# A change to a kernel

A Trainium2 kernel in raw Bass. Each change is traced through the code before it is run; then its result is given, and at the end why.

## The inputs

From the reference program:

~~~python
D_MODEL = 1024
BATCH = 1
SEQ = 1024
DEPTH = 2
GRID_W = 64
CTX_LEN = 256
HEAD_DIM = 64
ATT_WIDTH = D_MODEL // 2
ATT_HEADS = ATT_WIDTH // HEAD_DIM
LRU_WIDTH = D_MODEL // 2
LRU_BLOCKS = 8
LRU_BLOCK = LRU_WIDTH // LRU_BLOCKS
LRU_CONV = 4
LRU_PAD = (2, 1)
LRU_C = 8.0
IN_WIDTH_EVEN = 3 * ATT_WIDTH + 2 * LRU_WIDTH
WIN_ROWS_MAX = 8
WIN_COLS = 16
Q_ROWS = 2
SC_WIDTH = D_MODEL
SC_CONV = 3
SC_PAD = (1, 1)
FFN_HIDDEN = ((8 * D_MODEL + 3 * 256 - 1) // (3 * 256)) * 256
N_EVEN = (DEPTH + 1) // 2
N_ODD = DEPTH // 2
EPS = 1e-6
kernel_name = "hybrid_na_rglru_shortconv_dit"
_drawn_inputs = setup_inputs
def setup_inputs(seed: int = 0) -> dict:
    key = jax.random.key(seed)
    ks = iter(jax.random.split(key, 32))
    D = D_MODEL
    f32 = jnp.float32
    def nrm(shape, s):
        return s * jax.random.normal(next(ks), shape, f32)
    u = jax.random.uniform(next(ks), (N_EVEN, 2, LRU_WIDTH), f32, minval=0.9, maxval=0.999)
    p = u ** (1.0 / LRU_C)
    lam = jnp.log(p) - jnp.log1p(-p)
    return {
        "x": nrm((BATCH, SEQ, D), 1.0),
        "c": nrm((BATCH, D), 1.0),
        "ctx": nrm((BATCH, CTX_LEN, D), 1.0),
        "c_ctx": nrm((D,), 1.0),
        "mod_w": nrm((DEPTH, D, 6 * D), D ** -0.5),
        "mod_b": nrm((DEPTH, 6 * D), 0.02),
        "norm1_g": 1.0 + nrm((DEPTH, D), 0.05),
        "norm2_g": 1.0 + nrm((DEPTH, D), 0.05),
        "ffn_w_gu": nrm((DEPTH, D, 2 * FFN_HIDDEN), D ** -0.5),
        "ffn_w_down": nrm((DEPTH, FFN_HIDDEN, D), FFN_HIDDEN ** -0.5),
        "e_w_in": nrm((N_EVEN, D, IN_WIDTH_EVEN), D ** -0.5),
        "e_w_out": nrm((N_EVEN, ATT_WIDTH + LRU_WIDTH, D), (ATT_WIDTH + LRU_WIDTH) ** -0.5),
        "e_conv_w": nrm((N_EVEN, LRU_CONV, LRU_WIDTH), LRU_CONV ** -0.5),
        "e_conv_b": nrm((N_EVEN, LRU_WIDTH), 0.02),
        "e_lru_wr": nrm((N_EVEN, 2, LRU_BLOCKS, LRU_BLOCK, LRU_BLOCK), LRU_BLOCK ** -0.5),
        "e_lru_br": nrm((N_EVEN, 2, LRU_WIDTH), 0.02),
        "e_lru_wi": nrm((N_EVEN, 2, LRU_BLOCKS, LRU_BLOCK, LRU_BLOCK), LRU_BLOCK ** -0.5),
        "e_lru_bi": nrm((N_EVEN, 2, LRU_WIDTH), 0.02),
        "e_lru_lam": lam,
        "e_rpb": nrm((N_EVEN, ATT_HEADS, 2 * WIN_ROWS_MAX - 1, 2 * WIN_COLS - 1), 0.1),
        "o_w_in": nrm((N_ODD, D, 3 * SC_WIDTH), D ** -0.5),
        "o_conv_w": nrm((N_ODD, SC_CONV, SC_WIDTH), SC_CONV ** -0.5),
        "o_w_out": nrm((N_ODD, SC_WIDTH, D), SC_WIDTH ** -0.5),
        "final_g": 1.0 + nrm((D,), 0.05),
    }
def setup_inputs(seed=0):
    import zlib
    import numpy as np
    out = dict(_drawn_inputs(seed))
    spreads = {}
    factors = {'norm2_g': 2.744, 'e_lru_br': 8.0, 'e_lru_bi': 8.0, 'e_rpb': 8.0}
    for name, (base, spread) in spreads.items():
        noise = np.random.default_rng([zlib.crc32(name.encode()), seed]).standard_normal(out[name].shape)
        drawn = base * np.exp(spread * noise) if base else spread * noise
        out[name] = jnp.asarray(drawn.astype(out[name].dtype))
    for name, factor in factors.items():
        out[name] = (out[name] * factor).astype(out[name].dtype)
    return out
~~~

## The kernel

This version passes the check below. Parts that the changes do not touch are left out, as marked.

~~~python
from contextlib import ExitStack
import concourse.bass as bass
from concourse import mybir
ALU = mybir.AluOpType
ACT = mybir.ActivationFunctionType
AX_X = mybir.AxisListType.X
F32 = mybir.dt.float32
F32R = mybir.dt.float32r
P = 128
EPS = 1e-6
FAR = 1e30
GRID = 64
HALF = 512
UNIT = 1024
class Steps:
    def __init__(self, eng, sem):
        self.eng, self.sem, self.n, self.base = eng, sem, 0, 0
    def run(self, ins):
        ins.then_inc(self.sem, 1)
        self.n += 1
        self.eng.wait_ge(self.sem, self.base + self.n)
# ... lines 22 to 26 left out
def backbone(nc, t):
    x, context, out = t["x"], t["ctx"], t["out"]
    _, SEQ, D = x.shape
    CTX = context.shape[1]
    FT = D // P
    TT = SEQ // P
    CT = CTX // P
    KEYS = CTX + SEQ
    LT = t["e_conv_b"].shape[1] // P
    HID = t["ffn_w_down"].shape[1]
    ROUNDS = HID // (2 * P)
    _, HEADS, NR, NC = t["e_rpb"].shape
# ... lines 39 to 42 left out
    with es:
# ... lines 44 to 55 left out
        v_spill = nc.dram_tensor("v_spill", (P, TT + CT, LT * P), F32, kind="Internal").ap()
# ... lines 57 to 60 left out
        v_raw = at(25, "v_raw", [P, TT + CT, P])
# ... lines 62 to 70 left out
        x_rms = at(0, "x_rms", [P, FT, SEQ])
        act_hi = keep("act_hi", [P, FT, SEQ], F32R)
# ... lines 73 to 77 left out
        ident = keep("ident", [P, P])
        ones = keep("ones", [P, P])
# ... lines 80 to 84 left out
        gains = keep("gains", [P, 5, FT])
# ... lines 86 to 92 left out
        x_std = keep("x_std", [P, 3, TT + CT])
# ... lines 94 to 100 left out
        scaled = at(56, "scaled", [P, 3, HALF])
        x_in = at(32, "x_in", [P, TT + CT, D])
        ctx_t = at(72, "ctx_t", [P, FT, CTX])
        mod_row = at(83, "mod_row", [2, 2, UNIT])
        x_sq = at(92, "x_sq", [P, D])
        x_diag = at(32, "x_diag", [P, TT + CT, P])
# ... lines 107 to 135 left out
        ctx_hi = at(80, "ctx_hi", [P, FT, CTX], F32R)
        ctx_lo = at(88, "ctx_lo", [P, FT, CTX], F32R)
# ... lines 138 to 149 left out
        v_st = [at(80.5, "v_even", [P, 2, TT + CT, P], F32R), at(90.5, "v_odd", [P, 2, TT + CT, P], F32R)]
# ... lines 151 to 154 left out
        bank = es.enter_context(nc.psum_tensor("bank", [P, 8, HALF], F32))
# ... lines 156 to 167 left out
        s_par, s_ident, s_turn, s_par_t = sem("par_landed"), sem("ident_made"), sem("x_turned"), sem("par_turned")
        s_cond, s_param = sem("cond_ready"), sem("par_placed")
        s_x = [sem(f"x_landed{j}") for j in range(TT + CT)]
        s_xp, s_xsq, s_xstd, s_xinv = sem("x_placed"), sem("x_squared"), sem("x_rms_ready"), sem("x_inverse_ready")
        s_xm, s_xma = sem("x_modulated_by_dve"), sem("x_modulated_by_act")
# ... lines 173 to 181 left out
        s_sq, s_sum, s_ss, s_sqrt, s_rstd = sem("squared"), sem("summed"), sem("sumsq_in_psum"), sem("rms_ready"), sem("diag_ready")
        s_bc, s_scal, s_nhi, s_norm = sem("rstd_spread"), sem("scaled_ready"), sem("normed_hi"), sem("norm_done")
# ... lines 184 to 208 left out
        s_gu, s_silu, s_hidf = sem("gate_up_done"), sem("silu_ready"), sem("hidden_ready")
        s_hidh, s_hid = sem("hidden_hi"), sem("hidden_split")
        s_sg, s_cg, s_t = sem("short_done"), sem("cg_ready"), sem("t_ready")
        s_zf, s_zh, s_z = sem("z_ready"), sem("z_hi_ready"), sem("z_split")
        s_tz, s_gdiag = sem("t_pads_zero"), sem("gain_diag_ready")
        s_fscale, s_fturn, s_store = sem("fin_scale_ready"), sem("fin_turned"), (sem("stored0"), sem("stored1"))
        s_fra, s_frd = sem("fin_row_by_act"), sem("fin_row_by_dve")
        s_dve, s_act = sem("dve_step"), sem("exp_ready")
        s_alone = sem("waits_alone")
        def alone(eng):
            eng.sem_inc(s_alone, 1)
        NORMS = ([(h, 0, HALF, 0, mods, SH1), (h, 1, HALF, 0, mods, SH1), (ctx_t, 0, CTX, 1, mods_ctx, SH1)]
                 + [(h, a, HALF, 2, mods, SH2) for a in (0, 1)]
                 + [(h, a, HALF, 3, mods, MODS + SH1) for a in (0, 1)]
                 + [(h, a, HALF, 4, mods, MODS + SH2) for a in (0, 1)]
                 + [(h, a, HALF, None, None, None) for a in (0, 1)])
        N_X, N_CTX, N_F0, N_S, N_F1, N_END = 0, 2, 3, 5, 7, 9
# ... lines 226 to 232 stand in the diff
            return lo[0] * GRID, lo[0] != lo[1]
        V_TILES = TT + CT
        V_ORDER = list(range(TT, V_TILES)) + list(range(TT))
        STEPS = TT * HEADS
        BLOCKS = STEPS // 4
        LABELS = 6
        def slots(b):
            first, count = window(b)[0] // P, 4 + window(b)[1]
            labels = [c if b < 4 else TT - 1 - c for c in range(first, first + count)]
            return {slot_of(n): r for r, n in enumerate(labels)}
        def slot_of(n):
            return {LABELS - 1: 0, LABELS - 2: 6}.get(n, n)
        def spans(half):
            out_ = []
            for n in (1, 2, 3, 0, 4, 5):
                c = n if half == 0 else TT - 1 - n
                at_ = [i for i in range(4) for f, wide in (window(4 * half + i),) if f // P <= c < f // P + 4 + wide]
                out_.append((slot_of(n), c, at_[0], at_[-1] + 1))
            return out_[:3] + [(4 + x, TT + x, 0, 4) for x in range(CT)] + out_[3:]
# ... lines 252 to 274 left out
        def _(sp):
            w_in, w_out = t["e_w_in"][0], t["e_w_out"][0]
            AW = LT * P
            def load_unit(u, parity, src):
# ... lines 279 to 283 left out
                if len(src.shape) == 3:
                    dst = dst.rearrange("p (k m) -> p k m", k=src.shape[1])
                sp.dma_start(dst, src).then_inc(s_raw[parity], 16)
# ... lines 287 to 289 left out
            for src in (t["norm1_g"].rearrange("l (r c) -> (l r) c", c=P),
# ... lines 291 to 300 left out
                sp.dma_start(par_rows[r:r + src.shape[0], :], src).then_inc(s_par, 16)
                r += src.shape[0]
# ... lines 303 to 324 left out
            def load_mod(ring, layer, which, n, k):
# ... lines 326 to 328 left out
                sp.dma_start(ring[:, k % 2, :], mod_w[layer, bass.ds(which, 1), k].rearrange("a p n -> p (a n)")).then_inc(s_mu[k % 2], 16)
# ... lines 330 to 393 left out
            sp.wait_ge(s_v, CT)
# ... lines 395 to 448 left out
        def _(pool):
            steps = Steps(pool, s_bstep)
            steps.run(nc.gpsimd.memset(ident[:], 0.0))
            nc.gpsimd.affine_select(out=ident[:], in_=ident[:], compare_op=ALU.not_equal, fill=1.0, base=0,
# ... lines 453 to 455 left out
            nc.gpsimd.memset(ones[:], 1.0).then_inc(s_ident, 1)
# ... lines 457 to 461 left out
            def split(u, slot, parity, free=None):
# ... lines 463 to 466 left out
                nc.gpsimd.tensor_tensor(w_hi, raw[:, parity, :], ones[:, 0:1].to_broadcast([P, UNIT]),
                                        ALU.mult).then_inc(s_hi, 1)
                pool.wait_ge(s_hi, u + 1)
                nc.gpsimd.tensor_tensor(w_lo, raw[:, parity, :], w_hi, ALU.subtract).then_inc(s_split, 1)
# ... lines 471 to 478 left out
            pool.wait_ge(s_norm, 8 * (N_CTX + 1))
# ... lines 480 to 492 left out
            def preset_bias():
                pool.wait_ge(s_v, CT)
                steps.run(nc.gpsimd.memset(bias_t[:, :, EDGE:MID0], 0.0))
                steps.run(nc.gpsimd.memset(bias_t[:, :, MID0 + 9 * GRID:MID0 + 10 * GRID], FAR))
                steps.run(nc.gpsimd.memset(bias_t[0:64, :, MID0 + 8 * GRID:MID0 + 9 * GRID], FAR))
                nc.gpsimd.memset(bias_t[64:P, :, MID0:MID0 + GRID], FAR).then_inc(s_preset, 1)
                pool.wait_ge(s_preset, 1)
            def high(dst, src, n):
                return nc.gpsimd.tensor_tensor(dst, src, ones[:, 0:1].to_broadcast([P, n]), ALU.mult)
            def split_head(head, part):
# ... lines 503 to 512 left out
                nc.gpsimd.tensor_tensor(k_lo[:, slot, :], k_from[:], k_hi[:, slot, :], ALU.subtract).then_inc(s_hstep, 1)
                pool.wait_ge(s_hstep, 3 * head + 3)
                nc.gpsimd.tensor_tensor(q_st[64:P, slot, :], q_from[64:P, :], q_st[64:P, slot, :], ALU.subtract).then_inc(s_hd, 1)
                pool.wait_ge(s_hd, head + 1)
            def split_values(pair):
# ... lines 518 to 522 left out
                for hh in range(2):
                    steps.run(nc.gpsimd.tensor_tensor(v_st[hh][:, slot, :, own[hh]], v_raw[:, :, own[hh]],
                                                      ones[:, 0:64].rearrange("p (a c) -> p a c", a=1).to_broadcast([P, V_TILES, 64]), ALU.mult))
                for hh in range(2):
                    nc.gpsimd.tensor_tensor(v_st[hh][:, slot, :, own[1 - hh]], v_raw[:, :, own[hh]],
                                            v_st[hh][:, slot, :, own[hh]], ALU.subtract).then_inc(s_vp, 1)
# ... lines 529 to 535 left out
            def y_low(g):
                pool.wait_ge(s_yh, g + 1)
                nc.gpsimd.tensor_tensor(act_lo[block_of(g)], y_f[block_of(g)], act_hi[block_of(g)], ALU.subtract).then_inc(s_yl, 1)
                pool.wait_ge(s_yl, g + 1)
            def lru_low(j):
                pool.wait_ge(s_ylh, j + 1)
                nc.gpsimd.tensor_tensor(act_lo[:, LT + j, :], r_f[:, j, :], act_hi[:, LT + j, :], ALU.subtract).then_inc(s_yll, 1)
                pool.wait_ge(s_yll, j + 1)
            def out_weight(j):
# ... lines 545 to 551 left out
                nc.gpsimd.tensor_tensor(w_hi, raw[:, j % 2, :], ones[:, 0:1].to_broadcast([P, UNIT]),
# ... lines 553 to 556 left out
            def out_weight_low(j):
# ... lines 558 to 560 left out
                nc.gpsimd.tensor_tensor(w_lo, raw[:, j % 2, :], w_hi, ALU.subtract).then_inc(s_split, 1)
# ... lines 562 to 610 left out
        def _(pe):
            def product(dst, w, x_hi, x_lo, first, last):
# ... lines 613 to 615 left out
                return pe.matmul(dst, w_hi, x_lo, start=False, stop=last)
            def columns(dst, slot, a_hi, a_lo, sl, norm=None):
                w_hi, w_lo = w_slot(slot)
                for k in range(FT):
                    if norm is not None:
                        pe.wait_ge(s_norm, 8 * norm + k + 1)
                    w = (w_hi[:, k * P:(k + 1) * P], w_lo[:, k * P:(k + 1) * P])
                    mm = product(dst, w, a_hi[:, k, sl], a_lo[:, k, sl], k == 0, k == FT - 1)
                return mm
            def norm_sum(n):
                pe.wait_ge(s_sum, 8 * (n - N_F0 + 1))
                for j in range(NORMS[n][2] // P):
                    mm = pe.matmul(bank[:, 7, j:j + 1], sumsq[:, j * P:(j + 1) * P], ones[:, 0:1], start=True, stop=True)
                mm.then_inc(s_ss, 1)
            def norm_spread(n):
                pe.wait_ge(s_rstd, n - N_F0 + 2)
                for j in range(NORMS[n][2] // P):
                    mm = pe.matmul(bank[:, SPREAD[n], j * P:(j + 1) * P], ones[:, :], diag[:, j, :], start=True, stop=True)
                mm.then_inc(s_bc, 1)
            def mod_totals(n, acc):
                pe.wait_ge(s_macc, 8 * n + 10)
                for m in range(FT):
                    mm = pe.matmul(bank[:, 7, m:m + 1], acc[:, m * P:(m + 1) * P], ones[:, 0:1], start=True, stop=True)
                mm.then_inc(s_mfin, 1)
# ... lines 640 to 643 left out
                    if idx == 0 or idx >= turn:
                        pe.wait_ge(s_hup, n0 + max(idx - turn, 0) + (3 if idx else 2))
                    group(half, m, bank[:, 4 + idx % turn, :]).then_inc(s_out, 1)
                    if mod is not None and idx == 12:
                        mod_totals(mod, mod_acc_f)
                    if norm is not None and idx == 9:
                        norm_sum(norm)
                    if norm is not None and norm != N_END and idx == 11:
                        norm_spread(norm)
                if norm is not None and norm != N_END:
                    norm_sum(norm + 1)
            pe.sem_inc(s_mfin, 1)
            def first_mod(u):
                c, k = divmod(u, FT)
                pe.wait_ge(s_mod[u % 8], 16 * (u // 8 + 1))
                for a in range(2):
# ... lines 660 to 665 stand in the diff
                    pe.wait_ge(s_modrow_d, 1)
                    pe.wait_ge(s_modset, 2)
                for m in range(FT):
                    mm = pe.transpose(bank[:, 3, 2 * (c * FT + m):2 * (c * FT + m) + 2], mod_row[:, c, m * P:(m + 1) * P],
                                      ident[0:2, 0:2])
# ... lines 671 to 677 stand in the diff
                pe.wait_ge(s_x[tt], 16)
                if tt >= 2:
                    pe.wait_ge(s_xp, tt - 1)
                for f in range(FT):
# ... lines 682 to 703 stand in the diff
                for g, (unit, part) in enumerate(GROUPS):
                    if part == 0:
                        pe.wait_ge(s_split, 4 * i + unit + 1)
                    pe.wait_ge(s_projev, 10 * i + g + 1)
                    if part == 2:
                        mm = columns(bank[:, g % 5, 0:CTX], unit, ctx_hi, ctx_lo, slice(0, CTX), N_CTX)
                    else:
                        mm = columns(bank[:, g % 5, :], unit, act_hi, act_lo, slice(part * HALF, (part + 1) * HALF), part)
                    mm.then_inc(s_proj, 1)
                    if i and g == 6:
                        pe.wait_ge(s_gatev, 12 * i + 3)
                        mod_totals(i - 1, mod_acc_p)
            def gates(i):
                pe.wait_ge(s_conv, i + 2)
                pe.wait_ge(s_gw, i * 128 + 128)
                if i:
# ... lines 720 to 730 left out
            for n, tt in enumerate(V_ORDER):
                if n >= 4:
                    pe.wait_ge(s_vev, n - 3)
                a_hi, a_lo, c0 = (act_hi, act_lo, tt * P) if tt < TT else (ctx_hi, ctx_lo, (tt - TT) * P)
                for k in range(FT):
# ... lines 736 to 739 left out
                    mm = product(bank[:, n % 4, :], (a_hi[:, k, c0:c0 + P], a_lo[:, k, c0:c0 + P]),
                                 w_hi[:, sl], w_lo[:, sl], k == 0, k == FT - 1)
                mm.then_inc(s_v, 1)
# ... lines 743 to 746 left out
            def scores(s):
# ... lines 748 to 758 left out
                for dst, src, n in parts:
                    out_ = bank_f[:, dst:dst + n]
                    pe.matmul(out_, q, k_hi[:, hd % 2, src:src + n], start=True, stop=False)
                    mm = pe.matmul(out_, q, k_lo[:, hd % 2, src:src + n], start=False, stop=True)
                mm.then_inc(s_sc, 1)
            def turn_probs(s):
                p, of, (win, ctx0) = probs[s % 3], slots(s % TT), parts_of(s)
                tiles = {4 + x: ctx0 + x * P for x in range(CT)}
# ... lines 767 to 770 left out
                for n in sorted(tiles):
                    mm = pe.transpose(bank[:, 2 + 2 * (s % 2) + n // 4, n % 4 * P:(n % 4 + 1) * P], p[:, tiles[n]:tiles[n] + P], ident[:])
                mm.then_inc(s_pt, 1)
            def inverse_spread(g):
# ... lines 775 to 777 left out
                for j in range(4):
                    mm = pe.transpose(bank[:, 7, j * P:(j + 1) * P], inv[:, 4 * g + j:4 * g + j + 1].to_broadcast([P, P]), ident[:])
                mm.then_inc(s_spread, 1)
            def values(g, part):
# ... lines 782 to 788 left out
                for n in range(3 * part, min(3 * part + 3, len(every))):
                    to, tile, i0, i1 = every[n]
                    w, out_ = v_st[hd % 2][:, hd // 2 % 2, tile, :], bank[:, 6, i0 * P:i1 * P]
                    pe.matmul(out_, w, pt_hi[buf][:, i0:i1, to, :], start=n == 0, stop=False)
                    mm = pe.matmul(out_, w, pt_lo[buf][:, i0:i1, to, :], start=False, stop=n == len(every) - 1)
                if part == 2:
                    mm.then_inc(s_pv, 1)
            def project_out(half, m, dst, ks=None):
# ... lines 797 to 801 left out
                for k in order if ks is None else ks:
# ... lines 803 to 805 left out
                    mm = product(dst, w, act_hi[:, k, sl], act_lo[:, k, sl], k == LT, k == LT - 1)
                return mm
# ... lines 808 to 825 left out
            def ffn_round(layer, i, u0, norm_in, norm_out=None, mod=None, first=False):
                q0 = 4 * ROUNDS * layer
                for q in range(4):
                    half, tile = divmod(q, 2)
                    pe.wait_ge(s_hidf, 4 * i + (q0 + q + 1))
                    for a in range(2):
                        if half == 0:
                            pe.wait_ge(s_split, 6 * i + (u0 + 2 * tile + a + 1))
                        columns(bank[:, 2 * tile + a, :], 2 * tile + a, act_hi, act_lo,
# ... lines 835 to 837 left out
                def down(half, m, dst):
# ... lines 839 to 842 left out
                    for k in range(2):
                        w_hi, w_lo = w_slot(4 + k)
                        w = (w_hi[:, m * P:(m + 1) * P], w_lo[:, m * P:(m + 1) * P])
                        mm = product(dst, w, hid_hi[:, k, sl], hid_lo[:, k, sl], k == 0, k == 1)
                    return mm
# ... lines 848 to 854 left out
            def short_round(i, norm_out=None, first=False):
                for tile in range(2):
                    n = 4 * i + 2 * tile
                    for g, (unit, half) in enumerate(((0, 0), (1, 0), (0, 1), (1, 1), (2, 0), (2, 1))):
# ... lines 859 to 866 left out
                        columns(bank[:, g % 4, :], (3 * tile + unit) % 4, act_hi, act_lo,
# ... lines 868 to 870 left out
                def down(half, m, dst):
# ... lines 872 to 875 left out
                    for k in range(2):
                        w_hi, w_lo = w_slot(2 + k)
                        w = (w_hi[:, m * P:(m + 1) * P], w_lo[:, m * P:(m + 1) * P])
                        mm = product(dst, w, z_hi[:, k, sl], z_lo[:, k, sl], k == 0, k == 1)
                    return mm
# ... lines 881 to 893 left out
            for tt in range(TT):
# ... lines 895 to 901 left out
                for f in range(FT):
                    b = 2 * (tt % 2) + f // 4
                    mm = pe.matmul(bank[:, b, (f % 4) * P:(f % 4 + 1) * P], h[:, f, tt * P:(tt + 1) * P], gain_diag[:, f, :],
                                   start=True, stop=True)
                    if f % 4 == 3:
                        mm.then_inc(s_fturn, 1)
# ... lines 908 to 910 left out
        def _(act):
            def square(n, f, ready=None):
                src, half, w, *_ = NORMS[n]
# ... lines 914 to 917 left out
                nc.scalar.activation(sq[:, f % 2, 0:w], src[:, f, cols(n)], ACT.Square).then_inc(s_sq, 1)
            def rms(n):
                act.wait_ge(s_ss, n - N_F0 + 1)
                nc.scalar.activation(std[:, 0, 0:NORMS[n][2] // P], bank[:, 7, 0:NORMS[n][2] // P], ACT.Sqrt,
                                     bias=eps_t[:, 0:1], scale=1.0 / D).then_inc(s_sqrt, 1)
            def modulate(n, f):
                _, half, w, gain, shift, which = NORMS[n]
                act.wait_ge(s_scal, 8 * (n - N_F0) + f + 1)
                dst = act_hi[:, f, cols(n)]
                nc.scalar.activation(dst, scaled[:, (8 * n + f) % 3, 0:w], ACT.Identity, bias=shift[:, which, f:f + 1]).then_inc(s_nhi, 1)
# ... lines 928 to 930 left out
                rms(n)
                for f in range(2):
                    square(n + 1, f, (s_hup, n0 + FT + f + 3))
                for f in range(FT):
                    if n != N_END:
                        modulate(n, f)
                    if f + 2 < FT:
                        square(n + 1, f + 2, (s_hup, n0 + FT + f + 5))
                rms(n + 1)
                if n != N_END:
                    for f in range(FT):
                        modulate(n + 1, f)
            act.sem_inc(s_projev, 5)
            act.sem_inc(s_gatev, 3)
            act.sem_inc(s_qk, 16)
            for tt in range(TT + CT):
# ... lines 947 to 953 stand in the diff
                act.wait_ge(s_x[tt], 16)
                if tt:
                    act.wait_ge(s_xsq, tt)
                nc.scalar.activation(x_sq[:], x_in[:, tt, :], ACT.Square, accum_out=x_std[:, 0, tt:tt + 1]).then_inc(s_xsq, 1)
# ... lines 958 to 963 stand in the diff
                act.wait_ge(s_modmm, FT * (c + 1))
                for a in range(2 - c):
                    nc.scalar.copy(mod_row[:, c, a * HALF:(a + 1) * HALF], bank[0:2, 4 + 2 * c + a, :]).then_inc(s_modrow, 1)
            act.wait_ge(s_xp, TT)
            act.dma_start(h_spill, h[:, :, :]).then_inc(s_spill, 16)
# ... lines 969 to 986 stand in the diff
                def out_of(g):
                    act.wait_ge(s_proj, 10 * i + g + 1)
                act.wait_ge(s_conv, i + 1)
                for g, (unit, part) in enumerate(GROUPS[:8]):
                    out_of(g)
                    w = CTX if part == 2 else HALF
                    if unit == 0:
                        dst = 2 if part == 2 else CTX + 5 + part * HALF
                        nc.scalar.copy(x_pad[:, dst:dst + w], bank[:, g % 5, 0:w]).then_inc(s_projev, 1)
                        continue
                    if g == 1:
                        act.wait_ge(s_qk, 80 * i + 16)
                    o = 2 * (unit - 1) + part
                    nc.scalar.activation(qk_out[:, o, 0:w], bank[:, g % 5, 0:w], ACT.Copy,
                                         scale=-(64 ** -0.5) if unit == 1 else 1.0).then_inc(s_projev, 1)
                    act.wait_ge(s_projev, 10 * i + (5 + g + 1))
# ... lines 1003 to 1012 left out
                for g in range(12):
# ... lines 1014 to 1016 left out
                    nc.scalar.activation((lru_i if m % 2 else lru_r)[:, m // 2, lo:lo + w], bank[:, 5 + g % 3, 0:w], ACT.Tanh,
                                         bias=half_b[:, of:of + 1], scale=0.5).then_inc(s_gatev, 1)
                act.wait_ge(s_gatev, 12 * i + 15)
                act.wait_ge(s_rfree, i + 1)
                for d in range(2):
                    sp = sp2[:, i + d * LT:i + d * LT + 1]
                    nc.scalar.activation(lru_q[:, d, :], lru_r[:, d, :], ACT.Tanh, bias=sp, scale=sp).then_inc(s_s, 1)
                for d in range(2):
                    sp = sp4[:, i + d * LT:i + d * LT + 1]
                    nc.scalar.activation(lru_r[:, d, :], lru_r[:, d, :], ACT.Exp, bias=sp, scale=sp).then_inc(s_s, 1)
# ... lines 1027 to 1030 left out
            for n, tt in enumerate(V_ORDER):
# ... lines 1032 to 1034 left out
                nc.scalar.copy(v_tok[:, n % 5, :], bank[:, n % 4, :]).then_inc(s_vev, 1)
                act.wait_ge(s_vev, n + 1)
                act.dma_start(v_spill[:, tt, :], v_tok[:, n % 5, :]).then_inc(s_vst[n % 5], 16)
            def exps(s):
                w = width(s) + CTX
                act.wait_ge(s_min, s + 1)
                nc.scalar.activation(probs[s % 3][:, 0:w], probs[s % 3][:, 0:w], ACT.Exp, bias=low_all[:, s:s + 1], scale=-1.0,
                                     accum_out=sums[:, s:s + 1]).then_inc(s_exp, 1)
            def turned_high(s):
# ... lines 1044 to 1052 left out
                nc.scalar.copy(pt_hi[g % 2][:, i, 0:n, :], bank_f[:, o:o + n * P].rearrange("p (c n) -> p c n", n=P)).then_inc(s_pth, 1)
            def inverse_rows(g):
# ... lines 1055 to 1058 left out
                nc.scalar.copy(inv_rows[rows, :], bank[rows, 7, :]).then_inc(s_invr, 1)
            def y_high(g):
                act.wait_ge(s_yf, g + 1)
                nc.scalar.copy(act_hi[block_of(g)], y_f[block_of(g)]).then_inc(s_yh, 1)
            def low_part_moved(g):
                act.wait_ge(s_pv, g + 1)
                nc.scalar.copy(y_f[block_of(g)], bank[block_of(g + 2)[0], 6, :]).then_inc(s_moved, 1)
            def lru_high(j):
# ... lines 1067 to 1069 left out
                nc.scalar.copy(act_hi[:, LT + j, :], r_f[:, j, :]).then_inc(s_ylh, 1)
# ... lines 1071 to 1085 left out
            def ffn_round(layer, i):
                q0 = 4 * ROUNDS * layer
                for q in range(4):
# ... lines 1089 to 1093 left out
                    nc.scalar.copy(hid_hi[:, tile, half * HALF:(half + 1) * HALF], hid_f[:, q % 2, :]).then_inc(s_hidh, 1)
# ... lines 1095 to 1099 left out
            def short_round(i):
                for tile in range(2):
                    n = 4 * i + 2 * tile
                    for half in range(2):
                        act.wait_ge(s_sg, 12 * i + (6 * tile + 2 * half + 1))
                        nc.scalar.copy(cg_sb[:, half, :], bank[:, 2 * half, :]).then_inc(s_cg, 1)
                    for half in range(2):
                        act.wait_ge(s_zf, n + half + 3)
                        nc.scalar.copy(z_hi[:, tile, half * HALF:(half + 1) * HALF], z_f[:, half, :]).then_inc(s_zh, 1)
# ... lines 1109 to 1116 left out
            for tt in range(TT):
# ... lines 1118 to 1121 left out
                nc.scalar.activation(fin_rows[:, tt % 2, 0:HALF], bank[:, 2 * (tt % 2), :], ACT.Copy,
                                     scale=fin_scale[:, tt:tt + 1]).then_inc(s_fra, 1)
        @block.vector
        def _(dve):
            steps = Steps(dve, s_dve)
            V = nc.vector
            def add_squares(n, f):
                w = NORMS[n][2]
# ... lines 1130 to 1134 left out
                else:
                    dve.wait_ge(s_sum, 8 * (n - N_F0) + f)
                    V.tensor_tensor(sumsq[:, 0:w], sumsq[:, 0:w], sq[:, f % 2, 0:w], ALU.add).then_inc(s_sum, 1)
            def inverse_rms(n):
                dve.wait_ge(s_sqrt, n - N_F0 + 1)
                if 0 < n < N_END:
                    dve.wait_ge(s_bc, n)
                w = NORMS[n][2] // P
                if n >= N_END:
                    V.reciprocal(fin_scale[:, w * (n - N_END):w * (n - N_END + 1)], std[:, 0, 0:w]).then_inc(s_fscale, 1)
                    return
                steps.run(V.reciprocal(std[:, 1, 0:w], std[:, 0, 0:w]))
                for j in range(w):
                    last = V.tensor_scalar(diag[:, j, :], ident[:], std[:, 1, j:j + 1], None, ALU.mult)
                last.then_inc(s_rstd, 1)
            def scale(n, f):
                src, half, w, gain, *_ = NORMS[n]
                dve.wait_ge(s_bc, n + 1)
                dve.wait_ge(s_norm, 8 * n + f - 2)
                V.scalar_tensor_tensor(out=scaled[:, (8 * n + f) % 3, 0:w], in0=src[:, f, cols(n)], scalar=gains[:, gain, f:f + 1],
                                       in1=bank[:, SPREAD[n], 0:w], op0=ALU.mult, op1=ALU.mult).then_inc(s_scal, 1)
            def low(n, f):
                _, _, w, _, shift, which = NORMS[n]
                dve.wait_ge(s_nhi, 8 * n + f + 1)
                V.scalar_tensor_tensor(out=act_lo[:, f, cols(n)], in0=scaled[:, (8 * n + f) % 3, 0:w], scalar=shift[:, which, f:f + 1],
                                       in1=act_hi[:, f, cols(n)], op0=ALU.add, op1=ALU.subtract).then_inc(s_norm, 1)
            def apply_norm(n, between=lambda f: None):
                scale(n, 0)
                scale(n, 1)
                for f in range(FT):
                    low(n, f)
                    if f + 2 < FT:
                        scale(n, f + 2)
                    between(f)
            def update(n0, idx, gate, turn=2):
# ... lines 1170 to 1172 left out
                from_ = idx if isinstance(n0, int) and n0 == 0 and idx < 2 else 4 + idx % turn
                V.scalar_tensor_tensor(out=dst, in0=bank[:, from_, :], scalar=mods[:, gate, m:m + 1], in1=dst,
                                       op0=ALU.mult, op1=ALU.add).then_inc(s_hup, 1)
            def mod_unit(n, k, ring, acc):
# ... lines 1177 to 1180 left out
                else:
                    dve.wait_ge(s_macc, 8 * n + (k + 2))
                    ins = V.scalar_tensor_tensor(out=acc[:], in0=ring[:, k % 2, :], scalar=cond[:, k, 0:1], in1=acc[:],
                                                 op0=ALU.mult, op1=ALU.add)
                ins.then_inc(s_macc, 1)
            def mod_set(n, row):
                dve.wait_ge(s_mfin, n + 2)
                V.tensor_tensor(mods[:, bass.ds(row, 1), :].rearrange("p a f -> p (a f)"), bank[:, 7, 0:FT],
                                mod_bias[:, bass.ds(row, 1), :].rearrange("p a f -> p (a f)"), ALU.add).then_inc(s_mset, 1)
            def set_gains(*sets):
                for k, src, which, g in sets:
                    last = V.scalar_tensor_tensor(out=gains[:, k, :], in0=src[:, which, :], scalar=1.0, in1=par[:, g:g + FT],
                                                  op0=ALU.add, op1=ALU.mult)
                last.then_inc(s_const, 1)
# ... lines 1195 to 1211 left out
                    if f + 2 < FT:
                        add_squares(n + 1, f + 2)
                if n == N_END:
                    for f in range(FT):
                        between(f)
                    inverse_rms(n + 1)
                    return
                apply_norm(n, between)
                inverse_rms(n + 1)
                apply_norm(n + 1)
            def mod_first(c):
                dve.wait_ge(s_modt, c + 1)
                summed = bank[:, 3, 2 * c * FT:2 * (c + 1) * FT].rearrange("p (m j) -> p m j", j=2)
                for j, dst in enumerate((mods, mods_ctx)):
                    V.tensor_tensor(dst[:, c, :], summed[:, :, j], mod_bias[:, c, :], ALU.add).then_inc(s_modset, 1)
            for s, credits in ((s_conv, 1), (s_lru, 1), (s_macc, 2), (s_hup, 2),
# ... lines 1228 to 1234 stand in the diff
                dst = h[:, :, tt * P:(tt + 1) * P] if tt < TT else ctx_t[:, :, (tt - TT) * P:(tt - TT + 1) * P]
# ... lines 1236 to 1258 stand in the diff
            V.tensor_copy(mod_row[:, 1, HALF:UNIT], bank[0:2, 7, :]).then_inc(s_modrow_d, 1)
            mod_first(1)
            dve.wait_ge(s_modset, 2 * 2)
            set_gains((0, mods, SC1, PAR["n1"]), (1, mods_ctx, SC1, PAR["n1"]))
            dve.wait_ge(s_const, 2)
# ... lines 1264 to 1285 stand in the diff
            steps.run(V.reciprocal(y, y2))
            steps.run(V.tensor_tensor(y, e, y, ALU.mult))
            steps.run(V.tensor_tensor(y2, y, y, ALU.mult))
            steps.run(V.tensor_scalar(acc, y2, 1.0 / 17, 1.0 / 15, ALU.mult, ALU.add))
            for k in (13, 11, 9, 7, 5, 3, 1):
                steps.run(V.tensor_tensor(acc, acc, y2, ALU.mult))
                steps.run(V.tensor_scalar(acc, acc, 1.0 / k, None, ALU.add))
            steps.run(V.tensor_tensor(acc, acc, y, ALU.mult))
            steps.run(V.tensor_scalar(sp_t[:, 2, :], sp_t[:, 2, :], 0.0, 2.0, ALU.max, ALU.mult))
            steps.run(V.scalar_tensor_tensor(out=sp2[:], in0=acc, scalar=4.0, in1=sp_t[:, 2, :], op0=ALU.mult, op1=ALU.add))
            V.tensor_scalar(sp4[:], sp2[:], -2.0, None, ALU.mult).then_inc(s_const, 1)
            def convolve(i):
                dve.wait_ge(s_projev, 10 * i + 10)
                if i:
                    dve.wait_ge(s_gate, 12 * i)
                for j in range(4):
                    c = i + (PAR["conv_w"] + j * LT)
                    w, b = par[:, c:c + 1], par[:, i + PAR["conv_b"]:i + PAR["conv_b"] + 1]
                    for part, (src, dst, n) in enumerate(((0, 0, CTX), (CTX + 3, CTX, SEQ))):
                        win, xc = x_pad[:, src + j:src + j + n], x_conv[:, dst:dst + n]
                        if j == 0:
                            ins = V.tensor_scalar(xc, win, w, b, ALU.mult, ALU.add)
                        else:
                            ins = V.scalar_tensor_tensor(out=xc, in0=win, scalar=w, in1=xc, op0=ALU.mult, op1=ALU.add)
                        if part:
                            ins.then_inc(s_conv, 1) if j == 3 else steps.run(ins)
            def mod_part(n, k):
# ... lines 1313 to 1316 left out
                else:
                    dve.wait_ge(s_macc, 8 * n + (k + 2))
                    ins = V.scalar_tensor_tensor(out=mod_acc_p[:], in0=mod_in_p[k % 4][:], scalar=cond[:, k, 0:1],
                                                 in1=mod_acc_p[:], op0=ALU.mult, op1=ALU.add)
                ins.then_inc(s_macc, 1)
            def recur(i):
                for d in range(2):
                    dve.wait_ge(s_gatev, 12 * i + (3 + 6 * (d + 1)))
                    dve.wait_ge(s_conv, i + 2)
                    steps.run(V.scalar_tensor_tensor(out=lru_i[:, d, :], in0=lru_i[:, d, :], scalar=1.0, in1=x_conv[:],
                                                     op0=ALU.add, op1=ALU.mult))
                for k in range(4):
                    mod_part(i, k)
                for d in range(2):
                    R, I, Q = lru_r[:, d, :], lru_i[:, d, :], lru_q[:, d, :]
                    dve.wait_ge(s_rs, 2 * i + d + 1)
                    steps.run(V.scalar_tensor_tensor(out=Q, in0=R, scalar=1.0, in1=Q, op0=ALU.add, op1=ALU.mult))
                    steps.run(V.tensor_tensor(I, I, Q, ALU.mult))
                    if d == 0:
                        steps.run(V.tensor_tensor_scan(Q, R, I, 0.0, ALU.mult, ALU.add))
                    else:
                        rev, lat = slice(CTX - 1, None, -1), slice(KEYS - 1, CTX - 1, -1)
                        steps.run(V.tensor_tensor_scan(Q[:, rev], R[:, rev], I[:, rev], 0.0, ALU.mult, ALU.add))
                        steps.run(V.tensor_tensor_scan(Q[:, lat], R[:, lat], I[:, lat], Q[:, 0:1], ALU.mult, ALU.add))
                steps.run(V.tensor_tensor(lru_i[:, 0, 0:SEQ], lru_q[:, 0, CTX:], lru_q[:, 1, CTX:], ALU.add))
# ... lines 1342 to 1357 left out
            def logits(s):
# ... lines 1359 to 1372 left out
                else:
                    far = low_ctx[:, s:s + 1]
                    steps.run(V.tensor_tensor_reduce(out=probs[s % 3][:, w:w + CTX], in0=bank_f[:, w:w + CTX],
                                                     in1=zero[:, 0:1].to_broadcast([P, CTX]), scale=1.0, scalar=FAR, op0=ALU.add,
                                                     op1=ALU.min, accum_out=far))
                V.tensor_tensor_reduce(out=probs[s % 3][:, 0:w], in0=bank_f[:, 0:w], in1=bias_t[:, hd % 2, at0:at0 + w],
                                       scale=1.0, scalar=far, op0=ALU.add, op1=ALU.min,
                                       accum_out=low_all[:, s:s + 1]).then_inc(s_min, 1)
            def inverse_sums(g):
                dve.wait_ge(s_exp, 4 * g + 4)
                V.reciprocal(inv[:, 4 * g:4 * g + 4], sums[:, 4 * g:4 * g + 4]).then_inc(s_inv, 1)
            def turned_low(s):
# ... lines 1385 to 1388 left out
                V.tensor_tensor(pt_lo[g % 2][:, i, 0:n, :], bank_f[:, o:o + n * P].rearrange("p (c n) -> p c n", n=P),
                                pt_hi[g % 2][:, i, 0:n, :], ALU.subtract).then_inc(s_ptl, 1)
            def y_folded(g):
                y = y_f[block_of(g)]
                dve.wait_ge(s_moved, g + 1)
                V.tensor_tensor(y, bank[block_of(g)[0], 6, :], y, ALU.add).then_inc(s_fold, 1)
# ... lines 1395 to 1404 left out
            def hidden(layer, i, mod=None):
                q0 = 4 * ROUNDS * layer
                for q in range(4):
# ... lines 1408 to 1413 left out
                    V.tensor_tensor(hid_lo[:, tile, sl], hid_f[:, q % 2, :], hid_hi[:, tile, sl], ALU.subtract).then_inc(s_hid, 1)
# ... lines 1415 to 1440 left out
            def short(i):
                for tile in range(2):
# ... lines 1443 to 1449 left out
                    for j in range(3):
                        w = par[:, bass.ds(2 * i + (PAR["short_w"] + j * FT + tile), 1)]
                        if j == 0:
                            steps.run(V.tensor_scalar(conv_t[:], t_pad[:, 0:SEQ], w, None, ALU.mult))
                        else:
                            steps.run(V.scalar_tensor_tensor(out=conv_t[:], in0=t_pad[:, j:j + SEQ], scalar=w, in1=conv_t[:],
                                                             op0=ALU.mult, op1=ALU.add))
                    for half in range(2):
# ... lines 1458 to 1461 left out
                        V.tensor_tensor(z_lo[:, tile, sl], z_f[:, half, :], z_hi[:, tile, sl], ALU.subtract).then_inc(s_z, 1)
            with dve.Fori(0, FT // 2 - 1) as i:
                steps.begin_loop(i, 6)
# ... lines 1465 to 1467 left out
            steps.end_loop(FT // 2 - 1)
            short(FT // 2 - 1)
            last_updates(OUT_S + 16 * (FT // 2 - 1), MODS + G1, N_F1)
            dve.wait_ge(s_norm, 8 * N_END)
            for f in range(FT):
                last = V.tensor_scalar(gain_diag[:, f, :], ident[:], par[:, PAR["nf"] + f:PAR["nf"] + f + 1], None, ALU.mult)
            last.then_inc(s_gdiag, 1)
# ... lines 1475 to 1499 left out
~~~

## The check

Each version is built for the chip and then run in the instruction-level simulator with its race detector on. The run must end, and the outputs must be finite and agree with the reference within bounds. A version can fail by a data race, a semaphore race, a deadlock, NaN or inf, wrong values, a read of memory that it has not written, or a refusal by the build. The simulator fills memory that was never written with NaN and refuses most reads of bytes that still belong to an earlier tile. The race detector takes semaphore waits and drains, with what follows from them, as order. Queue order serves between TensorE's matmuls and transposes, except in the row-tile case below; on another engine it does not order a compute instruction's write after an earlier compute instruction's read, whatever the distance. It also counts as data races, when nothing orders them, two engines on one PSUM bank and 32-partition quadrant, reads included; two matmuls from different row tiles of one tiling mode into one bank and quadrant; and two Pool instructions in which different Q7 cores both read or both write the same 16 partitions, the cores being counted from each operand's start partition. A wait on an engine's compute instruction covers its earlier compute instructions. Most reads of SBUF or PSUM bytes last written under another tensor's name are refused, padding included.

## Change 1, to the kernel above

~~~diff
--- before.py
+++ after.py
@@ -226,7 +226,7 @@
         def cols(n):
             a, half, w, *_ = NORMS[n]
             return slice(half * HALF, half * HALF + w)
-        SPREAD = (0, 1, 2) + (6,) * 8
+        SPREAD = (0, 1, 5) + (6,) * 8
         PAR = dict(n1=0, n2=16, nf=32, conv_w=40, conv_b=56, br=60, bi=68, lam=76, short_w=84, c=108)
         def window(b):
             lo = [min(max(r - 4, 0), SEQ // GRID - 8) for r in (2 * b, 2 * b + 1)]
@@ -660,6 +660,10 @@
                     mm = pe.matmul(bank[0:2, 4 + 2 * c + a, :], cond[:, k, :], mod_ring[:, u % 8, a * HALF:(a + 1) * HALF],
                                    start=(k == 0), stop=(k == FT - 1))
                 mm.then_inc(s_modmm, 1)
+            def x_spread(n):
+                for j in range(NORMS[n][2] // P):
+                    mm = pe.matmul(bank[:, SPREAD[n], j * P:(j + 1) * P], ones[:, :], x_diag[:, 4 * n + j, :], start=True, stop=True)
+                mm.then_inc(s_bc, 1)
             def mod_turn(c):
                 pe.wait_ge(s_modrow, 2 + c)
                 if c:
@@ -671,7 +675,7 @@
                 mm.then_inc(s_modt, 1)
             pe.wait_ge(s_ident, 3)
             for tt in range(TT + CT):
-                if tt == 2:
+                if tt == 4:
                     pe.wait_ge(s_par, 16 * 12)
                     pe.transpose(bank[:, 7, 0:124], par_rows[:], ident[0:124, 0:124])
                     pe.transpose(bank[:, 7, 128:224], b_rows[:], ident[0:96, 0:96]).then_inc(s_par_t, 1)
@@ -682,22 +686,21 @@
                     b = 2 * (tt % 2) + f // 4
                     mm = pe.transpose(bank[:, b, (f % 4) * P:(f % 4 + 1) * P], x_in[:, tt, f * P:(f + 1) * P], ident[:])
                 mm.then_inc(s_turn, 1)
-                if tt >= 3:
-                    if tt == 3:
+                if tt >= 4:
+                    if tt == 4:
                         pe.wait_ge(s_cond, 2)
                         pe.wait_ge(s_param, 2)
-                    first_mod(tt - 3)
+                    first_mod(tt - 4)
             pe.wait_ge(s_xp, TT + CT)
-            for u in range(TT + CT - 3, 2 * FT):
+            for u in range(TT + CT - 4, 2 * FT):
                 first_mod(u)
                 if u == 9:
                     pe.wait_ge(s_rstd, 1)
-                    for n in (0, 1, 2):
-                        for j in range(NORMS[n][2] // P):
-                            mm = pe.matmul(bank[:, SPREAD[n], j * P:(j + 1) * P], ones[:, :], x_diag[:, 4 * n + j, :], start=True, stop=True)
-                        mm.then_inc(s_bc, 1)
+                    x_spread(0)
+                    x_spread(1)
                 if u == 12:
                     mod_turn(0)
+                    x_spread(N_CTX)
             mod_turn(1)
             pe.wait_ge(s_modset, 2 * 2)
             def project_in(i):
@@ -947,7 +950,7 @@
                 src = x[0, tt * P:(tt + 1) * P, :] if tt < TT else context[0, (tt - TT) * P:(tt - TT + 1) * P, :]
                 act.dma_start(x_in[:, tt, :], src).then_inc(s_x[tt], 16)
             for tt in range(TT + CT):
-                if tt == 3:
+                if tt == 6:
                     act.wait_ge(s_param, 1)
                     for j in range(2):
                         nc.scalar.activation(cond[:, :, j], par[:, PAR["c"] + j * FT:PAR["c"] + (j + 1) * FT], ACT.Silu).then_inc(s_cond, 1)
@@ -958,6 +961,11 @@
             act.wait_ge(s_xsq, TT + CT)
             act.wait_ge(s_ident, 2)
             nc.scalar.activation(x_std[:, 1, :], x_std[:, 0, :], ACT.Sqrt, bias=eps_t[:, 0:1], scale=1.0 / D).then_inc(s_xstd, 1)
+            act.wait_ge(s_xinv, 1)
+            act.wait_ge(s_turn, TT + CT)
+            for j in range(TT + CT):
+                last = nc.scalar.activation(x_diag[:, j, :], ident[:], ACT.Copy, scale=x_std[:, 2, j:j + 1])
+            last.then_inc(s_rstd, 1)
             act.wait_ge(s_const, 1)
             nc.scalar.activation(sp_t[:, 1, :], sp_t[:, 0, :], ACT.Exp, scale=-1.0).then_inc(s_act, 1)
             for c in range(2):
@@ -969,18 +977,22 @@
             act.wait_ge(s_const, 2)
             for n in (0, 1, 2):
                 src, _, w, gain, shift, which = NORMS[n]
-                from_, to = (src, ctx_hi) if n == N_CTX else (x_rms, act_hi)
                 for f in range(FT):
                     k = 8 * n + f
+                    if n == N_CTX:
+                        act.wait_ge(s_xm, FT + f + 1)
+                        nc.scalar.activation(ctx_hi[:, f, :], scaled[:, k % 3, 0:w], ACT.Identity,
+                                             bias=shift[:, which, f:f + 1]).then_inc(s_nhi, 1)
+                        continue
                     if f % 2:
                         if k >= 3:
                             act.wait_ge(s_norm, k - 2)
-                        nc.scalar.activation(scaled[:, k % 3, 0:w], from_[:, f, cols(n)], ACT.Identity, bias=shift[:, which, f:f + 1],
+                        nc.scalar.activation(scaled[:, k % 3, 0:w], x_rms[:, f, cols(n)], ACT.Identity, bias=shift[:, which, f:f + 1],
                                              scale=gains[:, gain, f:f + 1]).then_inc(s_xma, 1)
                         act.wait_ge(s_xma, k // 2 + 1)
                     else:
                         act.wait_ge(s_xm, k // 2 + 1)
-                    nc.scalar.copy(to[:, f, cols(n)], scaled[:, k % 3, 0:w]).then_inc(s_nhi, 1)
+                    nc.scalar.copy(act_hi[:, f, cols(n)], scaled[:, k % 3, 0:w]).then_inc(s_nhi, 1)
             act.wait_ge(s_norm, 8 * (N_CTX + 1))
             act.wait_ge(s_const, 3)
             for i in range(LT):
@@ -1228,7 +1240,7 @@
                                (s_hidf, 2), (s_zf, 2)):
                 dve.sem_inc(s, credits)
             for tt in range(TT + CT):
-                if tt == 2:
+                if tt == 4:
                     dve.wait_ge(s_par_t, 1)
                     V.tensor_copy(par[:], bank[:, 7, 0:124]).then_inc(s_param, 1)
                     V.tensor_copy(mod_bias[:, :, :].rearrange("p a f -> p (a f)"), bank[:, 7, 128:224]).then_inc(s_param, 1)
@@ -1236,23 +1248,18 @@
                 dve.wait_ge(s_turn, tt + 1)
                 b = 2 * (tt % 2) * HALF
                 V.tensor_copy(dst, bank_f[:, b:b + 2 * HALF].rearrange("p (f c) -> p f c", c=P)).then_inc(s_xp, 1)
+            dve.wait_ge(s_xstd, 1)
+            V.reciprocal(x_std[:, 2, :], x_std[:, 1, :]).then_inc(s_xinv, 1)
             dve.wait_ge(s_param, 2)
             lam = par[:, PAR["lam"]:PAR["lam"] + 8]
             steps.run(V.tensor_scalar(sp_t[:, 2, :], lam, -1.0, None, ALU.mult))
             V.tensor_tensor(sp_t[:, 0, :], sp_t[:, 2, :], lam, ALU.max).then_inc(s_const, 1)
             steps.run(V.tensor_scalar(half_b[:], par[:, PAR["br"]:PAR["br"] + 16], 0.5, None, ALU.mult))
-            dve.wait_ge(s_xstd, 1)
-            V.reciprocal(x_std[:, 2, :], x_std[:, 1, :]).then_inc(s_xinv, 1)
-            dve.wait_ge(s_xinv, 1)
-            for j in range(TT + CT):
-                last = V.tensor_scalar(x_diag[:, j, :], ident[:], x_std[:, 2, j:j + 1], None, ALU.mult)
-            last.then_inc(s_rstd, 1)
-            for n in (0, 1, 2):
+            for n in (0, 1):
                 dve.wait_ge(s_bc, n + 1)
                 for f in range(FT):
                     src, _, w, *_ = NORMS[n]
-                    to = src if n == N_CTX else x_rms
-                    steps.run(V.tensor_tensor(to[:, f, cols(n)], src[:, f, cols(n)], bank[:, SPREAD[n], 0:w], ALU.mult))
+                    steps.run(V.tensor_tensor(x_rms[:, f, cols(n)], src[:, f, cols(n)], bank[:, SPREAD[n], 0:w], ALU.mult))
                 if n == 1:
                     mod_first(0)
             dve.wait_ge(s_modmm, 2 * FT)
@@ -1264,22 +1271,34 @@
             def first_mod(k):
                 n, f = divmod(k, FT)
                 src, _, w, gain, shift, which = NORMS[n]
-                from_ = src if n == N_CTX else x_rms
-                V.tensor_scalar(scaled[:, k % 3, 0:w], from_[:, f, cols(n)], gains[:, gain, f:f + 1], shift[:, which, f:f + 1],
-                                ALU.mult, ALU.add).then_inc(s_xm, 1)
+                if n == N_CTX:
+                    dve.wait_ge(s_bc, N_CTX + 1)
+                    V.scalar_tensor_tensor(out=scaled[:, k % 3, 0:w], in0=ctx_t[:, f, :], scalar=gains[:, gain, f:f + 1],
+                                           in1=bank[:, SPREAD[n], 0:w], op0=ALU.mult, op1=ALU.mult).then_inc(s_xm, 1)
+                else:
+                    V.tensor_scalar(scaled[:, k % 3, 0:w], x_rms[:, f, cols(n)], gains[:, gain, f:f + 1], shift[:, which, f:f + 1],
+                                    ALU.mult, ALU.add).then_inc(s_xm, 1)
             def first_low(k):
                 n, f = divmod(k, FT)
                 a_hi, a_lo = (ctx_hi, ctx_lo) if n == N_CTX else (act_hi, act_lo)
                 w = NORMS[n][2]
                 dve.wait_ge(s_nhi, k + 1)
-                V.tensor_tensor(a_lo[:, f, cols(n)], scaled[:, k % 3, 0:w], a_hi[:, f, cols(n)], ALU.subtract).then_inc(s_norm, 1)
+                if n == N_CTX:
+                    V.scalar_tensor_tensor(out=ctx_lo[:, f, :], in0=scaled[:, k % 3, 0:w], scalar=NORMS[n][4][:, NORMS[n][5], f:f + 1],
+                                           in1=ctx_hi[:, f, :], op0=ALU.add, op1=ALU.subtract).then_inc(s_norm, 1)
+                else:
+                    V.tensor_tensor(a_lo[:, f, cols(n)], scaled[:, k % 3, 0:w], a_hi[:, f, cols(n)], ALU.subtract).then_inc(s_norm, 1)
             first_mod(0)
             first_mod(2)
             for k in range(3 * FT):
                 first_low(k)
-                if k % 2 and k + 3 < 3 * FT:
+                if k < 2 * FT - 3:
+                    ahead = (k + 3,) if k % 2 else ()
+                else:
+                    ahead = (k + 3,) if k + 3 < 3 * FT else ()
+                for a in ahead:
                     dve.wait_ge(s_norm, k + 1)
-                    first_mod(k + 3)
+                    first_mod(a)
             dve.wait_ge(s_act, 1)
             e, y, y2, acc = (sp_t[:, k, :] for k in (1, 3, 4, 0))
             steps.run(V.tensor_scalar(y2, e, 2.0, None, ALU.add))
~~~

### Trace

**1. Hunks in order.**
- `SPREAD[2]`: bank 2 becomes 5.
- PE: new `x_spread(n)` (bank `SPREAD[n]`, `x_diag`, `s_bc`).
- PE: parameter transposes (bank 7) move to tile 4. `first_mod(tt - 4)` runs for tt>=4, and the remainder starts at `TT + CT - 4`. Spreads 0 and 1 run at u=9, and spread 2 after `mod_turn(0)` at u=12.
- ACT: Silu into `cond` moves from tile 3 to tile 6.
- ACT: `x_diag` is now written here, behind `s_xinv` and `s_turn`, and increments `s_rstd`.
- ACT: the ctx pass is one Identity with bias from `scaled` to `ctx_hi`.
- DVE: parameter copies move to tile 4, the reciprocal comes earlier, the diag loop goes, and only n=0,1 go through `x_rms`.
- DVE: ctx `first_mod`/`first_low` become fused operations, with a new `ahead` schedule.

**2. Counts of the PE mod loop.** TT=8 and CT=2. Tiles 4..9 give u=0..5, and `range(6, 16)` gives 6..15. All 16 run once, so `s_modmm` reaches 16. Both u=9 and u=12 are in the second loop. The ring wait `16 * (u // 8 + 1)` still follows u.

**3. Can the start deadlock?** PE at tile 4 waits for `s_par`, transposes parameters, then needs `s_xp` >= 3, which DVE's tiles 0..2 give. DVE at tile 4 waits `s_par_t` 1, which PE gives before needing tile 4 copied. DVE then raises `s_param` to 2. PE after tile 4 waits `s_cond` 2. ACT reaches tile 6 through only `s_x` and `s_xsq` and waits `s_param` 1. Nothing in ACT's path needs PE beyond the parameter transposes. Tiles 5..9 follow. The cycle does not exist.

**4. The new ACT block.** ACT waits `s_xinv` 1. DVE gives it after ten copies and `s_xstd` 1, and ACT issues the Sqrt before that wait. Then comes `s_turn` 10, which PE reaches after `first_mod(4)`, needing `s_cond` 2 (already given) and ring loads 0..4. ACT raises `s_rstd` to 1, and PE needs it at u=9. ACT's next waits are `s_const` 1, which DVE gives right after the reciprocal, and `s_modmm` 8, reached at u=7. No circular wait shows.

**5. Do `x_diag` bytes collide?** `x_diag` is 10*128*4 = 5120 bytes at 32, over `x_in` tiles 0 and 1. Their readers are PE transposes (`s_turn` 10) and ACT squares (`s_xsq` 10, waited before the Sqrt). Both are ordered. `ident` was written by Pool: PE waited `s_ident` 3 before its first transpose, so `s_turn` carries that to ACT. `x_std[:, 2]` is covered by `s_xinv`. The operation is Copy with a [P,1] scale, the `scale * in` form the Trainium skill gives in "ScalarE: Activation LUTs". The increment on the last of ten covers the earlier ones.

**6. Does a later read of `x_diag` lose its bytes?** Spread 2 reads tiles 8 and 9 of it, now at u=12. The printed DVE writes nearby are `scaled` at 56, clear of 32..37. SP's loads in this period are left out, so no overwrite can be shown or claimed.

**7. Bank 5.** `first_mod` for c=0 writes `bank[0:2, 4 + a]`, so bank 5 holds the second half of row 0, finished at u=7. ACT copies both halves, taking `s_modrow` to 2. `mod_turn(0)` begins with `pe.wait_ge(s_modrow, 2 + c)`, i.e. 2, and `x_spread(N_CTX)` follows it. So ACT's bank 5 read is ordered before the PE write, and the c=0 accumulation is over. Rounds u=13..15 write banks 6 and 7, and the turns write bank 3.

DVE reads bank 5 only behind `dve.wait_ge(s_bc, N_CTX + 1)`, i.e. 3. The next printed use is `gates`, banks 5..7, behind `s_conv` i+2. That needs the convolution after all ten projections, and the ctx ones wait for `s_norm` up to 24. Every `first_mod` ctx read precedes that count. "PSUM — Partial Sum Buffer" in the Trainium skill asks for guarding by bank and quadrant, and this is so guarded.

**8. Banks 0, 1, 3 and 7.** Spreads 0 and 1 follow `pe.wait_ge(s_xp, TT + CT)`, so the tile copies are done. Bank 7's parameter data was read before `s_param` 2, which PE waited for at tile 4. Row 1's use of bank 7 begins at u=8. `mod_turn(1)` waits `s_modset` 2 before writing bank 3 again.

**9. `s_bc` and the DVE chain.** DVE needs `s_bc` 1 and 2, then `s_modt` 1, `s_modmm` 16, and its row copy. PE reaches these without waiting on `x_rms`. Total `s_bc` is still 3, matching `inverse_rms(3)` waiting for 3 and `scale(3, …)` for 4. `s_rstd` still starts at 1, as `norm_spread(3)` waiting 2 needs.

**10. `ahead` schedule.** Initial: 0 and 2. For k<13, odd k=1,3,…,11 give 4,6,…,14; even k give none. k=13 gives 16, 14 gives 17, 15 gives 18, and so on to k=20 giving 23. DVE thus makes even 0..14 and every 16..23, once each; ACT makes odd 1..15. `s_xm` is 8 after k=14 and 9 after k=16. ACT's ctx wait `FT + f + 1` is 9 at f=0 and 16 at f=7, which matches.

**11. The three `scaled` slots.** Writing k+3 reuses slot k%3 after `dve.wait_ge(s_norm, k + 1)`. Low k has finished, and it had waited for ACT's read through `s_nhi`. Example k=13: slot 1 is reused by 16 after `s_norm` 14. ACT's 15 writes slot 0 after `s_norm` 13, meaning low 12 is done. DVE's 18 writes slot 0 after low 15. For ctx, DVE's low reads its own `scaled` behind `s_nhi`, itself behind `s_xm`, so the same-engine read-after-write is covered. Last trip: 23 uses slot 2 after low 20; lows 21..23 need only ACT.

**12. Values for the context.** `NORMS[2]` is `(ctx_t, 0, CTX, 1, mods_ctx, SH1)`; indices 4 and 5 are shift and row. `scaled` is ctx * gain * rstd. ACT adds the shift and rounds to `ctx_hi`; DVE computes `(scaled + shift) - ctx_hi`. That is the same split `modulate` and `low` use. Raw `ctx_t` is now multiplied by the spread exactly once, since the in-place pass over it (n=2) is gone. The fused input has one PSUM tensor, which is allowed.

**13. Overlays and same-engine reads.** `ctx_t` was written by DVE's tile copies; DVE reads it after `s_bc` 3, which PE gave after `s_xp` 10. `ctx_hi` at 80 and `ctx_lo` at 88 overlap `mod_row` (83..91) and `x_sq` (92..96). ACT and DVE write them after `s_const` 2, behind `s_modset` 4, hence after both turns, while squares ended before `s_xstd`. `mods_ctx` and gains are behind the same waits.

**14. Weighing.** No printed line gives a race, a missing count or a wrong factor. The riskiest new access is the spread into bank 5, closed by `pe.wait_ge(s_modrow, 2 + c)` before it and `dve.wait_ge(s_bc, N_CTX + 1)` for its reader. The residue is the omitted SP code against the later `x_diag` read. The forecast is a pass.

Verdict before the run: it passes the check (chance of passing: 87 in 100).

### Result

The version passed the check. It also gave the right result on a Trainium2 chip.

## Why change 1 passed

A near version failed with a data race:

~~~text
PsumBankConflict: PSUM bank conflict (core 0): DVE READ(bank) and the earlier PE WRITE(bank) both use PSUM bank 2, partitions 0-31, and nothing orders them: the earlier instruction is PE instruction #191 and engine DVE is only synchronized with PE instructions through #140.
Prior Instruction I-1909 :  PE Matmult out=[dt.float32@bank_set+1024:[[4096, 128], [1, 512]]] in=[dt.float32r@act_lo_set+512:[[8192, 128], [1, 512]], dt.float32r@w_hi4_set:[[4096, 128], [1, 128]]] start_tensor_calc=False stop_tensor_calc=False tile_size=(128, 128) tile_position=(0, 0) 
[cut]
~~~

From that version to this one:

~~~diff
--- before.py
+++ after.py
@@ -227,5 +227,5 @@
             a, half, w, *_ = NORMS[n]
             return slice(half * HALF, half * HALF + w)
-        SPREAD = (0, 1, 2) + (6,) * 8
+        SPREAD = (0, 1, 5) + (6,) * 8
         PAR = dict(n1=0, n2=16, nf=32, conv_w=40, conv_b=56, br=60, bi=68, lam=76, short_w=84, c=108)
         def window(b):
@@ -661,4 +661,8 @@
                                    start=(k == 0), stop=(k == FT - 1))
                 mm.then_inc(s_modmm, 1)
+            def x_spread(n):
+                for j in range(NORMS[n][2] // P):
+                    mm = pe.matmul(bank[:, SPREAD[n], j * P:(j + 1) * P], ones[:, :], x_diag[:, 4 * n + j, :], start=True, stop=True)
+                mm.then_inc(s_bc, 1)
             def mod_turn(c):
                 pe.wait_ge(s_modrow, 2 + c)
@@ -693,10 +697,9 @@
                 if u == 9:
                     pe.wait_ge(s_rstd, 1)
-                    for n in (0, 1, 2):
-                        for j in range(NORMS[n][2] // P):
-                            mm = pe.matmul(bank[:, SPREAD[n], j * P:(j + 1) * P], ones[:, :], x_diag[:, 4 * n + j, :], start=True, stop=True)
-                        mm.then_inc(s_bc, 1)
+                    x_spread(0)
+                    x_spread(1)
                 if u == 12:
                     mod_turn(0)
+                    x_spread(N_CTX)
             mod_turn(1)
             pe.wait_ge(s_modset, 2 * 2)
~~~

The change keeps the context rstd in PSUM and lets DVE read it eight times, for k = 16 to 23, while PE has moved on. The first projections wait for `s_projev` at g + 1, and `act.sem_inc(s_projev, 5)` supplies those counts. Parts 0 and 1 wait for norms 0 and 1, not for the context reads. `bank[:, g % 5, :]` therefore reaches bank 2 at g = 2.

With `SPREAD` still `(0, 1, 2)`, that is the near version's message: a PE matmul of `act_lo_set+512` into `bank_set+1024` (2 * 512, bank 2), not ordered with a DVE read of bank 2.

`SPREAD = (0, 1, 5)` leaves banks 0 to 4 to the projections. Bank 5 is next used in `gates`, behind `s_conv` 2. One count is a credit and the other comes from DVE's own convolution, which likely follows the context reads in its queue (the call is left out).

Bank 5 first holds half of modulation row 0. `x_spread(N_CTX)` therefore comes after `mod_turn(0)`, whose `pe.wait_ge(s_modrow, 2 + c)` orders it after ACT's copies.

The rule is one engine at a time per PSUM bank and 32-partition quadrant, unless ordered. The check and message state it, and the Trainium skill's PSUM page calls it a real hardware error.

The trace in hindsight. The forecast was right. Step 7 decided it: bank 5 is free after `s_modrow` 2, and the next writer comes after DVE's reads. One of its reasons is false: "after all ten projections". `convolve` waits for `10 * i + 10`, and five of those counts are credits, so at i = 0 only five evictions are needed. The order holds through `s_conv`, which DVE itself raises. The trace did not say why bank 2 had to be given up; the near run supplies that.

Step 6 left open SP's loads over `x_diag`, and step 7 rests on partly left-out `gates` lines. The pass settles both for the simulator; the chip run gave the right result.

To carry over. When a PSUM value is no longer consumed at once but read over a longer phase, list every writer of its bank that may start in that phase, subtract initial semaphore credits from their waits, and check that the new bank's previous contents were read first.
